# A change to a kernel

A Trainium2 kernel in raw Bass. Each change is traced through the code before it is run; then its result is given, and at the end why.

## The inputs

From the reference program:

~~~python
D_MODEL = 1024
BATCH = 1
SEQ = 1024
DEPTH = 1
DEC_BATCH = 8
DEC_SEQ = 16
PAST_LEN = 512
CHUNK = 64
H_M = 4
DH_M = 256
W_M = H_M * DH_M
H_F = 16
DH_F = 64
W_F = H_F * DH_F
Q_BLOCK = 128
D_PLE = 256
PEER_HEADS = 8
PEER_KEYS = 128
PEER_N = PEER_KEYS * PEER_KEYS
PEER_DQ = 256
PEER_TOPK = 16
PEER_BLOCK = 128
EPS = 1e-6
_IN_SIZES = (W_M, W_M, W_M, W_M, H_M, H_M, W_F, W_F, W_F, H_F, D_MODEL, D_MODEL)
IN_COLS = sum(_IN_SIZES)
kernel_name = 'hybrid_mlstm_fox_peer_stream_step'
_drawn_inputs = setup_inputs
def setup_inputs(seed: int = 0) -> dict:
    key = jax.random.key(seed)
    ks = jax.random.split(key, 32)
    nrm = lambda i, shape, s: jax.random.normal(ks[i], shape, jnp.float32) * s
    D = D_MODEL
    return {
        'x_prompt': nrm(0, (BATCH, SEQ, D), 1.0),
        'x_sample': nrm(1, (DEC_BATCH, DEC_SEQ, D), 1.0),
        'p_prompt': nrm(2, (DEPTH, BATCH, SEQ, D_PLE), 1.0),
        'p_sample': nrm(3, (DEPTH, DEC_BATCH, DEC_SEQ, D_PLE), 1.0),
        'cache_fox_k': nrm(4, (DEPTH, DEC_BATCH, PAST_LEN, H_F, DH_F), 1.0),
        'cache_fox_v': nrm(5, (DEPTH, DEC_BATCH, PAST_LEN, H_F, DH_F), 1.0),
        'cache_fox_logf': jax.nn.log_sigmoid(3.0 + nrm(6, (DEPTH, DEC_BATCH, PAST_LEN, H_F), 0.5)),
        'state_mlstm_C': nrm(7, (DEPTH, DEC_BATCH, H_M, DH_M, DH_M), 0.1),
        'state_mlstm_n': nrm(8, (DEPTH, DEC_BATCH, H_M, DH_M), 0.1),
        'state_mlstm_m': nrm(9, (DEPTH, DEC_BATCH, H_M), 1.0),
        'norm_mix': 1.0 + nrm(10, (DEPTH, D), 0.02),
        'w_in': nrm(11, (DEPTH, D, IN_COLS), D ** -0.5),
        'mlstm_b_i': nrm(12, (DEPTH, H_M), 0.1),
        'mlstm_b_f': 3.0 + nrm(13, (DEPTH, H_M), 0.5),
        'fox_b_f': 3.0 + nrm(14, (DEPTH, H_F), 0.5),
        'w_br_m': nrm(15, (DEPTH, W_M, D), W_M ** -0.5),
        'w_br_f': nrm(16, (DEPTH, W_F, D), W_F ** -0.5),
        'w_out': nrm(17, (DEPTH, D, D), D ** -0.5),
        'norm_ffn': 1.0 + nrm(18, (DEPTH, D), 0.02),
        'peer_w_q': nrm(19, (DEPTH, D, PEER_HEADS * PEER_DQ), D ** -0.5),
        'peer_keys1': nrm(20, (DEPTH, PEER_HEADS, PEER_KEYS, PEER_DQ // 2), (PEER_DQ // 2) ** -0.5),
        'peer_keys2': nrm(21, (DEPTH, PEER_HEADS, PEER_KEYS, PEER_DQ // 2), (PEER_DQ // 2) ** -0.5),
        'peer_u': nrm(22, (DEPTH, PEER_N, D), D ** -0.5),
        'peer_v': nrm(23, (DEPTH, PEER_N, D), PEER_HEADS ** -0.5),
        'norm_ple': 1.0 + nrm(24, (DEPTH, D), 0.02),
        'w_ple_gate': nrm(25, (DEPTH, D, D), D ** -0.5),
        'w_ple_proj': nrm(26, (DEPTH, D_PLE, D), D_PLE ** -0.5),
        'norm_final': 1.0 + nrm(27, (D,), 0.02),
    }
def setup_inputs(seed=0):
    import zlib
    import numpy as np
    out = dict(_drawn_inputs(seed))
    spreads = {}
    factors = {'cache_fox_logf': 4.277, 'norm_ffn': 2.698, 'norm_ple': 48.406, 'norm_final': 9.698}
    for name, (base, spread) in spreads.items():
        noise = np.random.default_rng([zlib.crc32(name.encode()), seed]).standard_normal(out[name].shape)
        drawn = base * np.exp(spread * noise) if base else spread * noise
        out[name] = __import__('jax').numpy.asarray(drawn.astype(out[name].dtype))
    for name, factor in factors.items():
        out[name] = (out[name] * factor).astype(out[name].dtype)
    return out
~~~

## The kernel

This version passes the check below. Parts that the changes do not touch are left out, as marked.

~~~python
from contextlib import ExitStack
import concourse.bass as bass
from concourse import mybir
F32 = mybir.dt.float32
U32 = mybir.dt.uint32
ALU = mybir.AluOpType
ACT = mybir.ActivationFunctionType
AX = mybir.AxisListType
P = 128
D = 1024
KD = D // P
SEQ, NSEQ, DSEQ, PAST = 1024, 8, 16, 512
# ... lines 13 to 16 left out
H_F, DF = 16, 64
# ... lines 18 to 36 left out
class Stage:
# ... lines 38 to 49 left out
    def sb(self, name, shape, dt=F32):
        return self.ctx.enter_context(self.nc.sbuf_tensor(f"{self.tag}_{name}", shape, dt))
    def ps(self, name, shape):
        return self.ctx.enter_context(self.nc.psum_tensor(f"{self.tag}_psum_{name}", shape, F32))
# ... lines 54 to 56 left out
    def pool_sem(self, name):
        return self.ctx.enter_context(self.nc.semaphore(f"{self.tag}_{name}"))
    def sems(self, names):
        return [self.sem(n) for n in names.split()]
# ... lines 61 to 65 left out
class Constants:
    def __init__(self, K, st):
        self.K = K
        self.filled, self.ident_cut, self.shaped, self.cut, self.reduced = st.sems(
            "filled ident_cut shaped cut reduced")
    def pool(self, pool):
        K = self.K
        pool.memset(K["ident"][:], 0.0).then_inc(self.filled, 1)
# ... lines 74 to 80 left out
        blocks = lambda t: t[:].rearrange("p (n j) -> p n j", n=NSEQ)
# ... lines 82 to 113 left out
class Norm:
    XB = 4
    def __init__(self, K, st, x, g_cols, nt, dest):
        self.K, self.x, self.g_cols, self.nt, self.dest = K, x, g_cols, nt, dest
# ... lines 118 to 120 left out
        self.half = [st.ps(f"half{h}", [P, 512]) for h in range(2)]
        self.gain_in, self.squared, self.meaned, self.rooted, self.inverted, self.normed, self.turned, self.stored = (
            st.sems("gain_in squared meaned rooted inverted normed turned stored"))
# ... lines 124 to 178 left out
def stage_front(nc, K, x, g_cols, aT, aT_later, w_in, z):
    with Stage(nc, "proj0") as st:
        U, nt = 3, FIRST
        STEPS = CHUNKS * nt
# ... lines 183 to 188 left out
        summed, read = st.sems("summed read")
# ... lines 190 to 238 left out
        def _(act):
# ... lines 240 to 242 left out
            for j in range(STEPS):
# ... lines 244 to 246 left out
                act.copy(zs[:, j % SLOTS, :], acc[j % SLOTS][:, 0:CW]).then_inc(read, 1)
# ... lines 248 to 266 left out
def stage_project(nc, K, aT, w_in, z, t0, nt, ex, g0, g1, sc, late):
    with Stage(nc, f"proj{t0}") as st:
        U = 3
        STEPS = CHUNKS * nt
# ... lines 271 to 279 left out
        summed, read = st.sems("summed read")
# ... lines 281 to 284 left out
        block = st.ctx.enter_context(nc.Block())
# ... lines 286 to 319 left out
        def _(act):
            for j in range(STEPS):
# ... lines 322 to 324 left out
                act.copy(zs[:, j % SLOTS, :], acc[j % SLOTS][:, 0:CW]).then_inc(read, 1)
# ... lines 326 to 340 left out
def eye_times(dve, K, out, cols, heads):
    return dve.tensor_tensor(out, K["ident"][:].unsqueeze(1).to_broadcast([P, heads, P]), bc(cols, [P, heads, P]),
                             ALU.mult)
class FoxPrompt:
    def __init__(self, nc, K, st, z, T, b0, b1):
        self.K, self.T, self.b0, self.b1 = K, T, b0, b1
        NB = self.NB = b1 - b0
        self.STEPS = H_F * NB
        self.W = b1 * P
        self.SBUFS = 2 if self.W <= 512 else 1
        self.zr = z[P:TOK, :].rearrange("(t p) n -> p t n", p=P)
        self.q, self.k, self.v = (st.sb(n, [P, 2, w, P]) for n, w in (("fq", NB), ("fk", b1), ("fv", b1)))
        self.qT, self.kT = st.sb("fqT", [DF + 1, 2, NB * P]), st.sb("fkT", [DF + 1, 2, b1 * P])
# ... lines 354 to 363 stand in the diff
        self.groups += [(self.k, self.kT, c, min(4, b1 - c), 1.0) for c in range(0, b1, 4)]
        assert len(self.groups) <= NB
        order = [("head", 0, g) for g in range(len(self.groups))]
        for s in range(self.STEPS + 1):
            order += [("head", hd, g) for hd, g in self.heads_at(s)]
            if s >= 1:
                order += [("prob", s - 1, r) for r in range(self.rounds(s - 1))]
        self.use = {key: n for n, key in enumerate(order)}
# ... lines 372 to 377 left out
    def heads_at(self, s):
        hd, g = s // self.NB + 1, s % self.NB
        return [(hd, g)] if hd < H_F and g < len(self.groups) else []
    def blocks(self, s):
        return self.b0 + s % self.NB + 1
    def rounds(self, s):
        return (self.blocks(s) + 3) // 4
    def score_bank(self, s):
        at = s % self.SBUFS * 512
        return self.s_ps[:, at:at + self.blocks(s) * P]
# ... lines 388 to 393 left out
    def sp_v(self, sp, i):
        if i >= 2:
            sp.wait_ge(self.mixed, (2 * i - 2) * self.NB)
        c = C_VF + i * P
        sp.dma_start(self.v[:, i % 2], self.zr[:, 0:self.b1, c:c + P]).then_inc(self.v_in[i % 2], 16)
    def sp_ck(self, sp, hd):
        if hd >= 2:
            sp.wait_ge(self.scored, (hd - 1) * self.NB)
        sp.dma_start(self.kT[DF:DF + 1, hd % 2, :], self.T["nck"][hd:hd + 1, 0:self.W]).then_inc(self.ck_in[hd % 2], 16)
    def sp_y(self, sp, i):
        sp.wait_ge(self.y_ready, (2 * i + 2) * self.NB)
# ... lines 405 to 414 left out
    def sp_step(self, sp, s):
        hd, b = divmod(s, self.NB)
        if b == 0 and 1 <= hd and hd + 1 < H_F:
            self.sp_ck(sp, hd + 1)
        if b == 1 and hd % 2 == 0 and hd >= 2 and hd < H_F:
            self.sp_y(sp, hd // 2 - 1)
            if hd // 2 + 1 < H_F // 2:
                self.sp_v(sp, hd // 2 + 1)
        if b == self.NB - 1 and hd % 2 == 0 and hd // 2 + 2 < H_F // 2:
            self.sp_qk(sp, hd // 2 + 2)
    def sp_last(self, sp):
        self.sp_y(sp, H_F // 2 - 1)
        for s in range(2):
            sp.wait_ge(self.y_out[s], H_F // 4 * 16)
    def pe_head(self, pe, hd, g):
# ... lines 430 to 432 left out
            pe.wait_ge(self.qk_in[i % 2], (i // 2 + 1) * 32)
        b = self.claim(pe, "head", hd, g)
        for c in range(n):
            mm = pe.transpose(b[0:DF, c * P:(c + 1) * P], src[:, i % 2, c0 + c, e * DF:(e + 1) * DF],
                              self.K["ident"][:])
        mm.then_inc(self.t_full, 1)
# ... lines 439 to 445 stand in the diff
        if s >= self.SBUFS:
            pe.wait_ge(self.expd, s - self.SBUFS + 1)
        out, n = self.score_bank(s), self.blocks(s) * P
        for c in range(0, n, 512):
            w = min(512, n - c)
            pe.matmul(out[:, c:c + w], self.qT[:, hd % 2, b * P:(b + 1) * P], self.kT[:, hd % 2, c:c + w],
                      start=True, stop=(c + w != n))
        pe.matmul(out[:, n - P:n], self.K["ident"][:], self.K["mask"][:], start=False, stop=True).then_inc(self.scored, 1)
    def pe_turn(self, pe, s, r):
        pe.wait_ge(self.expd, s + 1)
        b = self.claim(pe, "prob", s, r)
        for c in range(4 * r, min(4 * r + 4, self.blocks(s))):
            mm = pe.transpose(b[:, (c - 4 * r) * P:(c - 4 * r + 1) * P], self.prob[:, s % 2, c * P:(c + 1) * P],
                              self.K["ident"][:])
        mm.then_inc(self.t_full, 1)
    def pe_mix(self, pe, s, r):
        hd = s // self.NB
        i, e = divmod(hd, 2)
        n = self.blocks(s)
        pe.wait_ge(self.t_free, self.use["prob", s, r] + 1)
        if r == 0:
            pe.wait_ge(self.v_in[i % 2], (i // 2 + 1) * 16)
# ... lines 468 to 478 stand in the diff
        if s >= 2:
            dve.wait_ge(self.expd, s - 1)
        dve.tensor_reduce(self.nmax[:, s % 2:s % 2 + 1], self.score_bank(s), AX.X, ALU.max, negate=True
                          ).then_inc(self.maxed, 1)
    def dve_y(self, dve, s):
        hd, b = divmod(s, self.NB)
        i, e = divmod(hd, 2)
# ... lines 486 to 495 stand in the diff
        act.wait_ge(self.t_full, self.use["head", hd, g] + 1)
        if hd >= 2:
            act.wait_ge(self.scored, (hd - 1) * self.NB)
        act.mul(dst[0:DF, hd % 2, c0 * P:(c0 + n) * P], self.turns("head", hd, g)[0:DF, 0:n * P], scale).then_inc(self.t_free, 1)
    def act_exp(self, act, s):
        act.wait_ge(self.maxed, s + 1)
# ... lines 502 to 504 left out
        act.activation(self.prob[:, s % 2, 0:self.blocks(s) * P], self.score_bank(s), ACT.Exp,
                       bias=self.nmax[:, s % 2:s % 2 + 1], accum_out=self.total[:, s % 2:s % 2 + 1]).then_inc(self.expd, 1)
    def act_probs(self, act, s, r):
        n = min(4, self.blocks(s) - 4 * r)
        act.wait_ge(self.t_full, self.use["prob", s, r] + 1)
        if s >= 1:
            act.wait_ge(self.mixed, s)
        act.copy(self.probT[:, 4 * r * P:(4 * r + n) * P], self.turns("prob", s, r)[:, 0:n * P]).then_inc(self.t_free, 1)
class MlstmPrompt:
# ... lines 514 to 517 left out
    def __init__(self, nc, K, st, z, gates, C, m, T, c0, c1):
        H, DA = H_M, DM + 1
        self.nc, self.K, self.z, self.gates, self.C, self.m, self.T, self.c0, self.c1 = nc, K, z, gates, C, m, T, c0, c1
# ... lines 521 to 528 left out
        self.den, self.inv = st.sb("mden", [P, 1]), st.sb("minv", [P, 1])
        self.bank = [st.ps(f"m{n}", [P, 512]) for n in range(self.BANKS)]
        self.full = [st.sem(f"m_full{n}") for n in range(self.BANKS)]
        self.free = [st.sem(f"m_free{n}") for n in range(self.BANKS)]
        (self.set_up, self.q_in, self.k_in, self.v_in, self.o_in, self.gates_in, self.x_set, self.dx_set, self.chain,
         self.m_set, self.e1_set, self.dm_set, self.last_set, self.e2_set, self.w1_set, self.w2_set, self.wd_set,
         self.mixed, self.inter_set, self.kw_set, self.c_set, self.y_head, self.o_set, self.y_out, self.outs) = st.sems(
# ... lines 536 to 539 left out
    def group(self, c, name, h=0):
        at = {"sum": 0, "q0": 1, "q1": 2, "k0": 3, "k1": 4, "rows": 5, "last": 6, "rows_m": 7, "s": 8,
# ... lines 542 to 553 left out
    def rows(self, c):
        t = self.c0 + 1 + c
        return slice(t * P, (t + 1) * P)
# ... lines 557 to 590 left out
    def pe_slot(self, pe, c, k):
        K, H, DA = self.K, H_M, DM + 1
        if k == 1:
# ... lines 594 to 596 left out
            pe.matmul(b[:, 0:H], K["tri"][:], self.g8[:, H:2 * H], start=True, stop=True
                      ).then_inc(self.full[n % self.BANKS], 1)
        if k in (2, 3):
            src, come = ((self.q, self.q_in), (self.k, self.k_in))[k - 2]
            pe.wait_ge(come, c * 16 + 16)
            for j in range(2):
                n = self.group(c, ("q0", "q1", "k0", "k1")[2 * (k - 2) + j])
                b = self.claim(pe, n)
                for i in range(4):
                    mm = pe.transpose(b[:, i * P:(i + 1) * P], src[:, (4 * j + i) * P:(4 * j + i + 1) * P], K["ident"][:])
                mm.then_inc(self.full[n % self.BANKS], 1)
        if k in (4, 6):
            if k == 6:
                n = self.group(c, "last")
                b = self.claim(pe, n)
                pe.wait_ge(self.m_set, c + 1)
                pe.matmul(b[:, 0:2 * H], K["last"][:], self.Mm[:], start=True, stop=True
                          ).then_inc(self.full[n % self.BANKS], 1)
            name, ready, ones, d, mask = (("rows", self.dx_set, "ones", self.dx, "mask") if k == 4 else
                                          ("rows_m", self.dm_set, "negones", self.dM, "maskT"))
# ... lines 617 to 619 left out
            pe.matmul(b[:], K[ones][:], d[:].rearrange("p h t -> p (h t)"), start=True, stop=False)
            for h in range(H):
                mm = pe.matmul(b[:, h * P:(h + 1) * P], K["ident"][:], K[mask][:], start=False, stop=(h == H - 1))
# ... lines 623 to 633 left out
        if k >= 10 and k < 26 and k % 4 == 2:
            h = (k - 10) // 4
            if h == 0:
                pe.wait_ge(self.mixed, c + 1)
# ... lines 638 to 681 left out
    def dve_slot(self, dve, c, k):
        K, H, DA = self.K, H_M, DM + 1
# ... lines 684 to 699 left out
        if k == 5:
# ... lines 701 to 705 left out
            if c >= 1:
                self.wait_full(dve, self.group(c - 1, "last"))
# ... lines 708 to 710 left out
            dve.tensor_tensor(self.Mm[:, H:2 * H], self.b[:], self.Mm[:, 0:H], ALU.add).then_inc(self.m_set, 1)
# ... lines 712 to 727 left out
        if k == 9:
# ... lines 729 to 733 left out
            dve.tensor_tensor(self.A[:].rearrange("p h t -> p (h t)"), self.at(n)[:],
                              self.wD[:].rearrange("p h t -> p (h t)"), ALU.mult).then_inc(self.mixed, 1)
            dve.wait_ge(self.mixed, c + 1)
            dve.sem_inc(self.free[n % self.BANKS], 1)
            self.dve_kw(dve, c, 0)
        if k >= 11 and k < 26 and k % 4 == 3:
# ... lines 740 to 743 left out
            dve.tensor_tensor(self.num[:], self.at(n)[:, 0:DA], self.inter[:], ALU.add).then_inc(self.free[n % self.BANKS], 1)
# ... lines 745 to 759 left out
        if k >= 13 and k < 26 and k % 4 == 1:
            h = (k - 13) // 4
            for j in range(2):
                n = self.group(c, ("c0", "c1")[j], h)
                self.wait_full(dve, n)
                dve.scalar_tensor_tensor(out=self.C[:, 2 * h + j, :], in0=self.C[:, 2 * h + j, :], scalar=self.w2[:, h:h + 1],
                                         in1=self.at(n)[:, 0:DA], op0=ALU.mult, op1=ALU.add).then_inc(self.c_set, 1)
# ... lines 767 to 769 left out
    def act_slot(self, act, c, k):
# ... lines 771 to 785 left out
        if k == 7:
            n = self.group(c, "rows_m")
            self.wait_full(act, n)
            if c >= 1:
                act.wait_ge(self.mixed, c)
# ... lines 791 to 815 left out
class Gates:
    def __init__(self, K, st, z, bias, cache_lf, gates, ck_last, T, t0, nt, fx):
        self.K, self.z, self.bias, self.cache_lf, self.gates, self.ck_last, self.T = (
            K, z, bias, cache_lf, gates, ck_last, T)
# ... lines 820 to 823 left out
        self.rows, self.tiles = slice(t0 * P, (t0 + nt) * P), slice(t0, t0 + nt)
        self.f = gates[:, self.tiles, H_M:NG]
        if t0 == 0:
            self.b, self.e = st.sb("gb", [P, NG]), st.sb("ge", [P, nt, NG - H_M])
            self.one, self.lfT = st.sb("gone", [P, PAST + DSEQ]), st.sb("glfT", [H_F, nt * P])
            self.ck, self.nck = st.sb("gck", [H_F, NP]), st.sb("gnck", [H_F, NP])
            self.cs, self.csum, self.ncs = (st.sb(n, [P, PAST + DSEQ]) for n in ("gcs", "gcsum", "gncs"))
        else:
            self.b = fx.probT[:, 0:NG]
            self.e = fx.probT[:, P:P + nt * (NG - H_M)].rearrange("p (t g) -> p t g", t=nt)
            flat = fx.prob[:].rearrange("p s w -> p (s w)")
            self.one, self.lfT = flat[0:H_F, 0:nt * P], flat[0:H_F, nt * P:2 * nt * P]
            self.ck, self.nck = fx.y[:].rearrange("p s b d -> p (s b d)")[0:H_F, 0:NP], self.lfT
        (self.z_in, self.cache_in, self.biased, self.folded, self.expd, self.logd, self.ready, self.turned, self.copied,
         self.rows_out, self.new_in, self.summed, self.nck_out, self.outs) = st.sems(
# ... lines 839 to 851 left out
    def sp_rest(self, sp):
# ... lines 853 to 857 left out
        if self.t0 == 0:
# ... lines 859 to 861 left out
            for n in range(NSEQ):
                sp.dma_start(self.cs[n * H_F:(n + 1) * H_F, PAST:], T["lfT"][:, n * DSEQ:(n + 1) * DSEQ]
# ... lines 864 to 869 left out
    def dve_first(self, dve):
        gates, tiles = self.gates, self.tiles
        one = self.one[0:H_F, 0:self.NP]
        dve.memset(self.one[:], 1.0).then_inc(self.biased, 1)
        dve.wait_ge(self.z_in, 48)
        dve.tensor_tensor(gates[:, tiles, :], gates[:, tiles, :], self.b[:].unsqueeze(1).to_broadcast([P, self.nt, NG]),
                          ALU.add).then_inc(self.biased, 1)
        dve.wait_ge(self.biased, 2)
        dve.scalar_tensor_tensor(out=self.e[:], in0=self.f, scalar=-1.0, in1=self.f, op0=ALU.mult, op1=ALU.min
                                 ).then_inc(self.folded, 1)
# ... lines 880 to 883 left out
        dve.tensor_copy(self.lfT[:], self.tp[0:H_F, 0:self.nt * P]).then_inc(self.copied, 1)
        dve.wait_ge(self.copied, 1)
        dve.tensor_tensor_scan(self.ck[:], one, self.lfT[:, (self.p0 - self.t0) * P:],
                               0.0 if self.t0 == 0 else self.ck_last[:], ALU.mult, ALU.add).then_inc(self.summed, 1)
# ... lines 888 to 890 left out
    def dve_last(self, dve):
        if self.t0 == 0:
            dve.wait_ge(self.cache_in, 16)
            dve.wait_ge(self.new_in, 16 * NSEQ)
            dve.tensor_tensor_scan(self.csum[:], self.one[:, 0:PAST + DSEQ], self.cs[:], 0.0, ALU.mult, ALU.add
# ... lines 896 to 898 left out
    def act_first(self, act):
        act.wait_ge(self.folded, 1)
# ... lines 901 to 903 left out
    def pe_turn(self, pe):
        pe.wait_ge(self.ready, 1)
        for t in range(self.nt):
            mm = pe.transpose(self.tp[0:H_F, t * P:(t + 1) * P], self.gates[:, self.t0 + t, 2 * H_M:NG], self.K["ident"][:])
# ... lines 908 to 912 left out
def stage_attend(nc, K, z, bias, cache_lf, gates, ck_last, C, m, T, b0, b1, ex=None, g0=0, g1=0):
    with Stage(nc, f"att{b0}") as st:
        fx = FoxPrompt(nc, K, st, z, T, b0, b1)
# ... lines 916 to 918 left out
        STEPS = fx.STEPS
        PER_STEP = ml.SLOTS * (b1 - b0) // STEPS
        assert PER_STEP == 2
        slot = lambda s, half: divmod(2 * s + half, ml.SLOTS)
        def hosted(s, half):
            return ex.units(g0, g1, 2 * s + half, 2 * STEPS) if ex and s < STEPS else []
        block = st.ctx.enter_context(nc.Block())
        @block.sync
        def _(sp):
# ... lines 928 to 935 left out
            for s in range(STEPS):
                fx.sp_step(sp, s)
                for half in range(2):
                    ml.sp_step(sp, *slot(s, half))
                    for g, unit in hosted(s, half):
# ... lines 941 to 943 left out
            ga.sp_last(sp)
            if ex:
                ex.rows_end(sp, g1)
        @block.tensor
        def _(pe):
            for g in range(len(fx.groups)):
# ... lines 950 to 967 stand in the diff
        def _(act):
            for g in range(len(fx.groups)):
# ... lines 970 to 981 stand in the diff
                    fx.act_exp(act, s)
                for g, unit in hosted(s, 0):
                    ex.act_unit(act, g, unit)
                if s < STEPS:
                    ml.act_slot(act, *slot(s, 1))
                for g, unit in hosted(s, 1):
# ... lines 988 to 1013 left out
class FoxSample:
    S = PAST + DSEQ
    ST = PAST // P
    STEPS = 2 * NSEQ
    PAIR = 2 * DSEQ
    def __init__(self, nc, K, st, z, T):
        self.K, self.T, self.z = K, T, z
# ... lines 1021 to 1023 left out
        self.vn, self.ck = st.sb("svn", [DSEQ, 2, W_F]), st.sb("sck", [H_F, 2, self.S])
        self.kn, self.qd = st.sb("skn", [P, 2, KD, DSEQ]), st.sb("sqd", [P, 2, 2, 4, 2 * DSEQ])
        self.prob, self.probT = st.sb("sprob", [P, 2, self.S]), st.sb("sprobT", [P, 5 * P])
        self.nmax, self.total, self.inv = (st.sb(n, [P, 2]) for n in ("snmax", "stotal", "sinv"))
        self.y = st.sb("sy", [P, 2, 2 * DF])
        self.s_ps, self.t_ps, self.y_ps = st.ps("ss", [P, 1024]), st.ps("st", [P, 512]), st.ps("sy", [P, 512])
        (self.zeroed, self.qk_in, self.t_full, self.t_free, self.placed, self.scored, self.maxed, self.expd,
         self.inverted, self.mixed, self.y_ready) = st.sems(
# ... lines 1032 to 1042 left out
    def sp_v(self, sp, n):
        if n == 1:
            sp.wait_ge(self.t_full, 4)
        if n >= 2:
            sp.wait_ge(self.mixed, 2 * n - 2)
        sp.dma_start(self.vc[:, n % 2], self.T["cache_v"][n].rearrange("(c p) s -> p c s", p=P)).then_inc(
            self.vc_in[n % 2], 16)
        sp.dma_start(self.vn[:, n % 2], self.z[n * DSEQ:(n + 1) * DSEQ, C_VF:C_FF]).then_inc(self.vc_in[n % 2], 16)
# ... lines 1051 to 1064 left out
    def pool_y(self, pool, s):
        n, f = divmod(s, 2)
        pool.wait_ge(self.y_ready, s + 1)
        for h in range(8):
            c = W_M + (8 * f + h) * DF
            pool.dma_start(self.T["ycat"][n * DSEQ:(n + 1) * DSEQ, c:c + DF],
                           self.y[h * DSEQ:(h + 1) * DSEQ, f, h % 2 * DF:(h % 2 + 1) * DF]).then_inc(self.y_out[f], 16)
# ... lines 1072 to 1074 left out
    def pe_first(self, pe):
        pe.wait_ge(self.qk_in, 32)
        for g in range(4):
# ... lines 1078 to 1080 left out
            for c in range(4):
                at = (g % 2 * 4 + c) * P
                mm = pe.transpose(self.t_ps[:, c * P:(c + 1) * P], src[:, at:at + P], self.K["ident"][:])
            mm.then_inc(self.t_full, 1)
    def pe_scores(self, pe, s):
# ... lines 1086 to 1092 left out
        sel = self.K["headsel"][:, f].rearrange("p h q -> p (h q)")
        old, new = self.s_ps[:, 0:PAST], self.s_ps[:, PAST:self.S]
        for p in range(4):
            at = slice(self.PAIR * p, self.PAIR * (p + 1))
            pe.matmul(old[at], self.qd[:, b, f, p, :], self.kc[:, b, 4 * f + p, :], start=True, stop=False)
        for p in range(4):
            at = slice(self.PAIR * p, self.PAIR * (p + 1))
# ... lines 1100 to 1102 left out
        pe.matmul(new, self.K["ident"][:], self.K["masknew"][:], start=False, stop=True).then_inc(self.scored, 1)
    def pe_turn(self, pe, s, r):
        pe.wait_ge(self.expd, s + 1)
        pe.wait_ge(self.t_free, self.use(s, r))
        if r == 0:
            for c in range(self.ST):
                mm = pe.transpose(self.t_ps[:, c * P:(c + 1) * P], self.prob[:, s % 2, c * P:(c + 1) * P], self.K["ident"][:])
        else:
            mm = pe.transpose(self.t_ps[0:DSEQ, 0:P], self.prob[:, s % 2, PAST:self.S], self.K["ident"][:])
        mm.then_inc(self.t_full, 1)
    def pe_mix(self, pe, s):
# ... lines 1114 to 1118 left out
        if s >= 1:
            pe.wait_ge(self.y_ready, s)
        W = 2 * DF
        for c in range(self.ST):
            for p in range(4):
                at, cols = slice(self.PAIR * p, self.PAIR * (p + 1)), slice(f * 512 + p * W, f * 512 + (p + 1) * W)
                pe.matmul(self.y_ps[at, 0:W], self.probT[:, c * P + at.start:c * P + at.stop], self.vc[:, b, c, cols],
                          start=(c == 0), stop=False)
        for p in range(4):
            at, cols = slice(self.PAIR * p, self.PAIR * (p + 1)), slice(f * 512 + p * W, f * 512 + (p + 1) * W)
            mm = pe.matmul(self.y_ps[at, 0:W], self.probT[0:DSEQ, self.ST * P + at.start:self.ST * P + at.stop],
                           self.vn[:, b, cols], start=False, stop=True)
        mm.then_inc(self.mixed, 1)
# ... lines 1132 to 1136 left out
    def dve_place(self, dve, n):
# ... lines 1138 to 1141 left out
        for f in range(2):
            for e in range(2):
                dve.tensor_copy(self.qd[e * DF:(e + 1) * DF, b, f, :, e * DSEQ:(e + 1) * DSEQ],
                                self.qT[e * DF:(e + 1) * DF, 4 * f:4 * f + 4, t]).then_inc(self.placed, 1)
# ... lines 1146 to 1152 left out
    def dve_y(self, dve, s):
        n, f = divmod(s, 2)
        dve.wait_ge(self.expd, s + 1)
        dve.reciprocal(self.inv[:, f:f + 1], self.total[:, f:f + 1]).then_inc(self.inverted, 1)
        dve.wait_ge(self.inverted, s + 1)
        dve.wait_ge(self.mixed, s + 1)
        if n >= 1:
            dve.wait_ge(self.y_out[f], n * 8 * 16)
        dve.tensor_scalar(self.y[:, f, :], self.y_ps[:, 0:2 * DF], self.inv[:, f:f + 1], None, ALU.mult
                          ).then_inc(self.y_ready, 1)
# ... lines 1163 to 1175 left out
    def act_probs(self, act, s, r):
        act.wait_ge(self.t_full, self.use(s, r) + 1)
        if r == 0:
            if s >= 1:
                act.wait_ge(self.mixed, s)
            act.copy(self.probT[:, 0:PAST], self.t_ps[:]).then_inc(self.t_free, 1)
        else:
            act.copy(self.probT[0:DSEQ, PAST:PAST + P], self.t_ps[0:DSEQ, 0:P]).then_inc(self.t_free, 1)
class MlstmSample:
# ... lines 1185 to 1188 left out
    def __init__(self, nc, K, st, z, gates, T):
        H, DA, N = H_M, DM + 1, NSEQ
        self.K, self.z, self.gates, self.T = K, z, gates, T
# ... lines 1192 to 1200 left out
        self.x, self.b, self.rmax, self.m, self.den, self.inv = (
            st.sb(n, [P, 1]) for n in ("nx", "nb", "nrmax", "nm", "nden", "ninv"))
# ... lines 1203 to 1207 left out
        self.bank = [st.ps(f"n{n}", [P, 512]) for n in range(self.BANKS)]
        self.full = [st.sem(f"n_full{n}") for n in range(self.BANKS)]
        self.free = [st.sem(f"n_free{n}") for n in range(self.BANKS)]
        (self.set_up, self.state_in, self.z_in, self.c_cols, self.gates_in, self.x_set, self.dx_set, self.chain, self.m_set,
         self.e1_set, self.dm_set, self.e2_set, self.w1_set, self.w2_set, self.wd_set, self.wp_set, self.placed, self.mixed,
         self.inter_set, self.kw_set, self.c_set, self.y_head, self.o_set, self.y_out, self.outs) = st.sems(
# ... lines 1214 to 1219 left out
        at = {"sum": 0, "t": 1, "rows": 2, "last": 3, "rows_m": 4, "s": 5, "wp": 6, "n1": 7, "n2": 8, "c0": 9, "c1": 10}[name]
# ... lines 1221 to 1266 left out
    def sp_last(self, sp):
# ... lines 1268 to 1272 left out
        sp.dma_start(self.T["mm_s"], self.m_new[0:P:DSEQ, :]).then_inc(self.outs, 16)
        sp.wait_ge(self.outs, 32)
    def pe_slot(self, pe, i, k):
        K, DA, N = self.K, DM + 1, NSEQ
# ... lines 1277 to 1311 left out
        if k == 9:
# ... lines 1313 to 1318 left out
            pe.wait_ge(self.mixed, i + 1)
# ... lines 1320 to 1354 left out
    def dve_slot(self, dve, i, k):
        K, DA, N = self.K, DM + 1, NSEQ
# ... lines 1357 to 1375 left out
        if k == 4:
# ... lines 1377 to 1380 left out
            if i >= 1:
                self.wait_full(dve, self.group(i - 1, "last"))
# ... lines 1383 to 1385 left out
            dve.tensor_tensor(self.Mm[:, 1:2], self.b[:], self.Mm[:, 0:1], ALU.add).then_inc(self.m_set, 1)
# ... lines 1387 to 1402 left out
        if k == 8:
# ... lines 1404 to 1410 left out
            halves = self.qT[:].rearrange("p j (g e t) -> p j g e t", e=2, t=DSEQ)
# ... lines 1412 to 1419 left out
            dve.tensor_tensor(self.A[:], self.at(n)[:, 0:P], self.wD[:], ALU.mult).then_inc(self.mixed, 1)
            dve.wait_ge(self.mixed, i + 1)
# ... lines 1422 to 1430 left out
        if k == 11:
# ... lines 1432 to 1434 left out
            dve.tensor_tensor(self.num[:], self.at(n)[:, 0:DA], self.inter[:], ALU.add).then_inc(self.free[n % self.BANKS], 1)
# ... lines 1436 to 1446 left out
        if k >= 13 and k < 29 and k % 2 == 1:
            s = (k - 13) // 2
            for j in range(2):
                n = self.group(i, ("c0", "c1")[j], s)
                self.wait_full(dve, n)
                dve.scalar_tensor_tensor(out=C[:, s, j, :], in0=C[:, s, j, :], scalar=self.wc[:, s:s + 1],
                                         in1=self.at(n)[:, 0:DA], op0=ALU.mult, op1=ALU.add).then_inc(self.c_set, 1)
# ... lines 1454 to 1461 left out
    def act_slot(self, act, i, k):
# ... lines 1463 to 1477 left out
        if k == 6:
            n = self.group(i, "rows_m")
            self.wait_full(act, n)
            if i >= 1:
                act.wait_ge(self.mixed, i)
# ... lines 1483 to 1506 left out
        fx = FoxSample(nc, K, st, z, T)
        ml = MlstmSample(nc, K, st, z, gates, T)
        STEPS = fx.STEPS
# ... lines 1510 to 1585 left out
class Choice:
# ... lines 1587 to 1589 left out
    def __init__(self, K, st, sc, scratch, idx, gate, best, where, wheref):
        NB = 2 * PH
        self.K, self.sc, self.scratch, self.idx, self.gate = K, sc, scratch, idx, gate
# ... lines 1593 to 1601 left out
        self.chain, self.sc_read, self.shifted, self.expd, self.chosen = st.sems(
# ... lines 1603 to 1681 left out
        at = slice(tile * EXPERTS, (tile + 1) * EXPERTS)
# ... lines 1683 to 1717 left out
def stage_route(nc, K, x, z, gain_row, w_br_m, w_br_f, w_out, w_q, keys, idx, gate, T, tiles, sc):
    t0, nt = min(tiles), len(tiles)
    with Stage(nc, f"rt{t0}") as st:
# ... lines 1721 to 1724 left out
        yc, yT, gz = st.sb("yc", [P, 2 * D]), st.sb("yT", [P, 2 * KD, P]), st.sb("gz", [P, 2 * D])
# ... lines 1726 to 1733 left out
        bank = [st.ps(f"b{n}", [P, 512]) for n in range(RING)]
        s_ps = st.ps("s", [P, NB * PKEYS])
        (kg_in, ramp_set, y_in, g_in, x_in, gated, merged, squared, meaned, rooted, inverted, xp_set, scored,
         s_out) = st.sems(
# ... lines 1738 to 1918 left out
        def _(act):
            def take(n, dst):
                wait_full(act, n)
                act.copy(dst.rearrange("p c t -> p (c t)"), bank[n % RING][:]).then_inc(free[n % RING], 1)
# ... lines 1923 to 1952 left out
            def scores_out(t):
# ... lines 1954 to 1956 left out
                act.copy(sc[:].rearrange("p b k -> p (b k)"), s_ps[:]).then_inc(s_out, 1)
# ... lines 1958 to 1976 left out
        def _(dve):
            def merge(t, g):
# ... lines 1979 to 1988 left out
                else:
# ... lines 1990 to 1992 left out
                    dve.tensor_tensor(mg[:, c], mg[:, c], gz[:, f], ALU.add).then_inc(merged, 1)
            def add(t, g):
# ... lines 1995 to 2002 left out
                dve.tensor_tensor(h[:, c], bank[n % RING][:], xt[:, c], ALU.add).then_inc(free[n % RING], 1)
            def mean(t):
                dve.wait_ge(squared, t + 1)
                dve.tensor_scalar(ms, ss, 1.0 / D, EPS, ALU.mult, ALU.add).then_inc(meaned, 1)
# ... lines 2007 to 2051 left out
class Experts:
# ... lines 2053 to 2056 left out
    def __init__(self, nc, K, ctx, tile0, nt, idx, gate, uv_tab, T, by_pool=False):
        def sb(name, shape, dt=F32):
            return ctx.enter_context(nc.sbuf_tensor(f"ex{tile0}_{name}", shape, dt))
        def sem(name):
            return ctx.enter_context(nc.semaphore(f"ex{tile0}_{name}"))
        G = self.G
        self.K, self.idx, self.gate, self.uv_tab, self.T = K, idx, gate, uv_tab, T
# ... lines 2064 to 2098 left out
    def dve_end(self, dve, t):
# ... lines 2100 to 2102 left out
        dve.tensor_tensor(self.sum[:], self.acc[:, 0, :], self.acc[:, 1, :], ALU.add).then_inc(self.joined, 1)
    def dve_unit(self, dve, g, unit):
# ... lines 2105 to 2110 left out
        if unit < G:
# ... lines 2112 to 2116 left out
            dve.tensor_tensor_reduce(self.uv[:, slot, 0:D], self.uv[:, slot, 0:D], self.xp[:], 1.0, 0.0, ALU.mult,
                                     ALU.add, self.dot[:, g % 2, j:j + 1]).then_inc(self.dotted, 1)
# ... lines 2119 to 2125 left out
        else:
# ... lines 2127 to 2132 left out
            dve.scalar_tensor_tensor(out=self.acc[:, j % 2, :], in0=self.uv[:, slot, D:2 * D],
                                     scalar=self.wt[:, g % 2, j:j + 1], in1=self.acc[:, j % 2, :],
                                     op0=ALU.mult, op1=ALU.add).then_inc(self.added, 1)
# ... lines 2136 to 2139 left out
    def act_tile(self, act, t):
# ... lines 2141 to 2143 left out
        act.copy(self.xp[:], self.x_next[:]).then_inc(self.xp_set, 1)
# ... lines 2145 to 2147 left out
        act.copy(self.acc[:, 0, :], self.h_next[:]).then_inc(self.acc_set, 1)
# ... lines 2149 to 2194 left out
class Dense:
# ... lines 2196 to 2200 left out
    def __init__(self, nc, K, st, t0, idx, gate, ud, vd, T):
        self.K, self.t0, self.idx, self.gate, self.ud, self.vd, self.T = K, t0, idx, gate, ud, vd, T
# ... lines 2203 to 2212 left out
        (self.iota_set, self.split, self.x_in, self.h_in, self.turned, self.turned_out, self.one1,
         self.spread, self.cleared, self.kept, self.begun, self.scored, self.geluted, self.weighed, self.mixed,
         self.out_set, self.out_done) = st.sems(
# ... lines 2216 to 2246 left out
    def sp_v(self, sp, c, q, fresh):
        if not fresh:
            sp.wait_ge(self.mixed, c - 3)
# ... lines 2250 to 2290 left out
        at = self.idx[:, self.t0 * EXPERTS:(self.t0 + DENSE) * EXPERTS]
# ... lines 2292 to 2309 left out
    def dve_weigh(self, dve, c):
# ... lines 2311 to 2313 left out
        if c >= 4:
            dve.wait_ge(self.mixed, c - 3)
# ... lines 2316 to 2340 left out
    def act_out(self, act):
        act.wait_ge(self.mixed, CH)
        for t in range(DENSE):
            act.copy(self.big[:, t, :], self.banks[t][:]).then_inc(self.out_set, 1)
# ... lines 2345 to 2375 left out
        at = q % 2 * 512
# ... lines 2377 to 2380 left out
    def pe_mix(self, pe, c, q, last):
# ... lines 2382 to 2387 left out
        mm.then_inc(self.mixed, 1)
# ... lines 2389 to 2419 left out
        after = {ROUND * UNITS * (q + 1) // BLK - 1: q for q in range(BLK)}
# ... lines 2421 to 2480 left out
def stage_ple(nc, K, g_cols, w_gate, w_proj, gain_row, pT, T, t0, nt):
    with Stage(nc, f"ple{t0}") as st:
# ... lines 2483 to 2490 left out
        (gain_in, wg_in, wp_in, gb_in, squared, meaned, rooted, inverted, normed, turned, turned_out, gated,
         projected, sig_set, scaled, h3_set, squared3, meaned3, rooted3, inverted3, y_set) = st.sems(
# ... lines 2493 to 2497 left out
        block = st.ctx.enter_context(nc.Block())
        rows = lambda i: slice((t0 + i) * P, (t0 + i + 1) * P)
# ... lines 2500 to 2525 left out
        def _(act):
            def front(i):
# ... lines 2528 to 2544 left out
            front(0)
            for i in range(nt):
                if i + 1 < nt:
                    front(i + 1)
                back(i)
        @block.tensor
        def _(pe):
            def turn(i):
# ... lines 2553 to 2555 left out
                for k in range(KD):
                    mm = pe.transpose(t_ps[:, k * P:(k + 1) * P], en[:, k * P:(k + 1) * P], K["ident"][:])
# ... lines 2558 to 2582 left out
        def _(dve):
            def front(i):
                dve.wait_ge(squared, i + 1)
                dve.tensor_scalar(ms[:, 0:1], ss[:, 0:1], 1.0 / D, EPS, ALU.mult, ALU.add).then_inc(meaned, 1)
# ... lines 2587 to 2595 left out
            def back(i):
# ... lines 2597 to 2603 left out
                dve.tensor_tensor(h3[:], h[:, i % 2, :], sg[:, i % 2, :], ALU.add).then_inc(h3_set, 1)
                dve.wait_ge(squared3, i + 1)
                dve.tensor_scalar(ms[:, 1:2], ss[:, 1:2], 1.0 / D, EPS, ALU.mult, ALU.add).then_inc(meaned3, 1)
# ... lines 2607 to 2614 left out
            front(0)
            dve.wait_ge(gb_in, 16)
            for i in range(nt):
                if i + 1 < nt:
                    front(i + 1)
                back(i)
def trunk_kernel(nc, A, O):
# ... lines 2622 to 2624 left out
    T.update(
        lfT=scratch("lfT", (H_F, P)),
        nck=scratch("nck", (H_F, SEQ)),
        ncs=scratch("ncs", (NSEQ, H_F, PAST + DSEQ)),
        ycat=scratch("ycat", (TOK, W_M + W_F)),
        h=scratch("h", (TOK, D)),
        xp=scratch("xp", (TOK, D)),
        h2=scratch("h2", (TOK, D)),
        W=scratch("W", (NBLK, P, DENSE * P, BLK)),
        cache_kT=A["cache_kT"], cache_v=A["cache_v"], C0=A["C0"], n0=A["n0"], m0=A["m0"],
    )
# ... lines 2636 to 2645 stand in the diff
        idx, gate = sb("idx", [P, NT * EXPERTS + Experts.G], U32), sb("gate", [P, NT * EXPERTS])
        K["ramp"] = sb("ramp", [P, TOPK])
        def right(name, shape):
            return nc.sbuf_tensor(name, shape, F32, side="right")
        def route(tiles, sc):
            stage_route(nc, K, A["x"], z, A["norm_ffn"], A["w_br_m"], A["w_br_f"], A["w_out"], A["w_q"], A["keys"], idx, gate,
                        T, tiles, sc)
        with ExitStack() as front:
            fsb = lambda name, shape: front.enter_context(nc.sbuf_tensor(name, shape, F32))
            gates, ck_last = fsb("gates", [P, NT, NG]), fsb("ck_last", [H_F, 1])
# ... lines 2656 to 2665 stand in the diff
            with ExitStack() as rings:
                ex = Experts(nc, K, rings, 0, HOSTED, idx, gate, A["uv"], T)
                stage_project(nc, K, aT_later, A["w_in"], z, FIRST, NT - FIRST, ex, 0, EARLY, sc_0, FIRST - 1)
                scores_0.close()
                later.close()
                stage_attend(nc, K, z, A["gate_bias"], A["cache_lf"], gates, ck_last, C, m, T, FIRST - 1, PT, ex, EARLY, ex.GROUPS)
            sc_3 = ctx.enter_context(right("sc_3", [P, 2 * PH, PKEYS]))
            route([6, 7, 8, 3, 4, 5], sc_3)
        with ExitStack() as rings:
# ... lines 2675 to 2677 left out
_OUTS = dict(y=(TOK, D), fox_k=(TOK, W_F), fox_v=(TOK, W_F), fox_lf=(TOK, H_F),
             mC_p=(H_M, DM, DM), mn_p=(P, 2 * H_M), mm_p=(1, H_M),
             mC_s=(NSEQ, H_M, DM, DM), mn_s=(P, NSEQ * H_M * 2), mm_s=(NSEQ, H_M))
def kernel(**inputs):
# ... lines 2682 to 2684 left out
    I = {k: np.asarray(v) for k, v in inputs.items()}
# ... lines 2686 to 2688 left out
    laid = dict(
        x=np.concatenate([I["x_sample"].reshape(-1, D), I["x_prompt"].reshape(SEQ, D)]),
        pT=c(np.concatenate([I["p_sample"].reshape(NSEQ * DSEQ, -1), I["p_prompt"].reshape(SEQ, -1)]).T),
        norm_mix=cols(I["norm_mix"]), w_in=slices(I["w_in"][0], CW),
        gate_bias=np.concatenate([I["mlstm_b_i"], I["mlstm_b_f"], I["fox_b_f"]], axis=1),
        cache_lf=c(I["cache_fox_logf"][0].transpose(0, 2, 1).reshape(NSEQ * H_F, PAST)),
# ... lines 2695 to 2718 left out
    def both(a, *tail):
        return a[P:].reshape(1, 1, SEQ, *tail), a[:P].reshape(1, NSEQ, DSEQ, *tail)
    y_p, y_s = both(g["y"], D)
    k_p, k_s = both(g["fox_k"], H_F, DF)
    v_p, v_s = both(g["fox_v"], H_F, DF)
    l_p, l_s = both(g["fox_lf"], H_F)
# ... lines 2725 to 2728 left out
~~~

## The check

Each version is built for the chip and then run in the instruction-level simulator with its race detector on. The run must end, and the outputs must be finite and agree with the reference within bounds. A version can fail by a data race, a semaphore race, a deadlock, NaN or inf, wrong values, a read of memory that it has not written, or a refusal by the build. The simulator fills memory that was never written with NaN and refuses most reads of bytes that still belong to an earlier tile.

## Change 1, to the kernel above

~~~diff
--- before.py
+++ after.py
@@ -354,10 +354,13 @@
         self.prob, self.probT = st.sb("fprob", [P, 2, self.W]), st.sb("fprobT", [P, self.W])
         self.nmax, self.total, self.inv = (st.sb(n, [P, 2]) for n in ("fnmax", "ftotal", "finv"))
         self.y = st.sb("fy", [P, 2, NB, P])
+        self.yT, self.fold = st.sb("fyT", [P, 2, P]), st.sb("ffold", [P, DF])
         self.s_ps, self.y_ps = st.ps("fs", [P, 1024]), st.ps("fy", [P, 512])
         self.t_bank = [st.ps(f"ft{n}", [P, 512]) for n in range(2)]
+        self.yT_ps, self.sum_ps = self.y_ps[:, 0:P], self.y_ps[:, P:P + DF]
         (self.ones_set, self.t_full, self.t_free, self.scored, self.maxed, self.expd, self.inverted, self.mixed,
-         self.y_ready) = st.sems("f_ones_set f_t_full f_t_free f_scored f_maxed f_expd f_inverted f_mixed f_y_ready")
+         self.y_ready, self.y_copied, self.folded) = st.sems(
+            "f_ones_set f_t_full f_t_free f_scored f_maxed f_expd f_inverted f_mixed f_y_ready f_y_copied f_folded")
         self.qk_in, self.ck_in, self.v_in, self.y_out = (
             [st.sem(f"f_{n}{s}") for s in range(2)] for n in ("qk_in", "ck_in", "v_in", "y_out"))
         self.groups = [(self.q, self.qT, c, min(4, NB - c), DF ** -0.5) for c in range(0, NB, 4)]
@@ -439,7 +442,7 @@
     def pe_scores(self, pe, s):
         hd, b = divmod(s, self.NB)
         if s == 0:
-            pe.wait_ge(self.ones_set, 1)
+            pe.wait_ge(self.ones_set, 2)
         if b == 0:
             pe.wait_ge(self.t_free, self.use["head", hd, len(self.groups) - 1] + 1)
             pe.wait_ge(self.ck_in[hd % 2], (hd // 2 + 1) * 16)
@@ -468,11 +471,27 @@
             if s >= 1:
                 pe.wait_ge(self.y_ready, s)
         for c in range(4 * r, min(4 * r + 4, n)):
-            mm = pe.matmul(self.y_ps[:, 0:DF], self.probT[:, c * P:(c + 1) * P],
-                           self.v[:, i % 2, c, e * DF:(e + 1) * DF], start=(c == 0), stop=(c == n - 1))
+            half = slice(c % 2 * DF, (c % 2 + 1) * DF)
+            mm = pe.matmul(self.yT_ps[half, :], self.v[:, i % 2, c, e * DF:(e + 1) * DF],
+                           self.probT[:, c * P:(c + 1) * P], start=(c < 2), stop=(c >= n - 2))
         if r == self.rounds(s) - 1:
             mm.then_inc(self.mixed, 1)
+    def halves(self, s):
+        return slice(0, DF if self.blocks(s) == 1 else P)
+    def act_y(self, act, s):
+        act.wait_ge(self.mixed, s + 1)
+        if s >= 2:
+            act.wait_ge(self.folded, s - 1)
+        at = self.halves(s)
+        act.copy(self.yT[at, s % 2, :], self.yT_ps[at, :]).then_inc(self.y_copied, 1)
+    def pe_fold(self, pe, s):
+        pe.wait_ge(self.y_copied, s + 1)
+        at = self.halves(s)
+        pe.matmul(self.sum_ps, self.yT[at, s % 2, :], self.fold[at, :], start=True, stop=True
+                  ).then_inc(self.folded, 1)
     def dve_first(self, dve):
+        dve.tensor_tensor(self.fold[:], self.K["ident"][:, 0:DF], self.K["ident"][:, DF:P], ALU.add
+                          ).then_inc(self.ones_set, 1)
         dve.memset(self.qT[DF:DF + 1, :, :], 1.0).then_inc(self.ones_set, 1)
     def dve_max(self, dve, s):
         dve.wait_ge(self.scored, s + 1)
@@ -486,10 +505,10 @@
         dve.wait_ge(self.expd, s + 1)
         dve.reciprocal(self.inv[:, s % 2:s % 2 + 1], self.total[:, s % 2:s % 2 + 1]).then_inc(self.inverted, 1)
         dve.wait_ge(self.inverted, s + 1)
-        dve.wait_ge(self.mixed, s + 1)
+        dve.wait_ge(self.folded, s + 1)
         if i >= 2:
             dve.wait_ge(self.y_out[i % 2], i // 2 * 16)
-        dve.tensor_scalar(self.y[:, i % 2, b, e * DF:(e + 1) * DF], self.y_ps[:, 0:DF], self.inv[:, s % 2:s % 2 + 1],
+        dve.tensor_scalar(self.y[:, i % 2, b, e * DF:(e + 1) * DF], self.sum_ps, self.inv[:, s % 2:s % 2 + 1],
                           None, ALU.mult).then_inc(self.y_ready, 1)
     def act_head(self, act, hd, g):
         _, dst, c0, n, scale = self.groups[g]
@@ -950,18 +969,21 @@
                 fx.pe_head(pe, 0, g)
             ga.pe_turn(pe)
             ga.pe_scores(pe)
-            for s in range(STEPS + 1):
+            for s in range(STEPS + 2):
                 if s < STEPS:
                     fx.pe_scores(pe, s)
+                if s >= 2:
+                    fx.pe_fold(pe, s - 2)
+                if s < STEPS:
                     for hd, g in fx.heads_at(s):
                         fx.pe_head(pe, hd, g)
                     ml.pe_slot(pe, *slot(s, 0))
-                if s >= 1:
+                if 1 <= s <= STEPS:
                     for r in range(fx.rounds(s - 1)):
                         fx.pe_turn(pe, s - 1, r)
                 if s < STEPS:
                     ml.pe_slot(pe, *slot(s, 1))
-                if s >= 1:
+                if 1 <= s <= STEPS:
                     for r in range(fx.rounds(s - 1)):
                         fx.pe_mix(pe, s - 1, r)
         @block.scalar
@@ -970,12 +992,14 @@
                 fx.act_head(act, 0, g)
             ga.act_first(act)
             ga.act_probs(act)
-            for s in range(STEPS + 1):
+            for s in range(STEPS + 2):
+                if s >= 2:
+                    fx.act_y(act, s - 2)
                 if s < STEPS:
                     for hd, g in fx.heads_at(s):
                         fx.act_head(act, hd, g)
                     ml.act_slot(act, *slot(s, 0))
-                if s >= 1:
+                if 1 <= s <= STEPS:
                     for r in range(fx.rounds(s - 1)):
                         fx.act_probs(act, s - 1, r)
                 if s < STEPS:
@@ -2636,10 +2660,8 @@
     with ExitStack() as ctx:
         def sb(name, shape, dt=F32):
             return ctx.enter_context(nc.sbuf_tensor(name, shape, dt))
-        K = {n: sb(n, [P, P]) for n in ("ident", "ones", "negones", "mask", "maskT", "tri", "bmask", "bmaskT", "btri",
-                                        "last", "blast")}
+        K = {n: sb(n, [P, P]) for n in ("ident", "ones", "negones", "mask", "maskT", "tri", "last")}
         K["pick"], K["inblock"] = sb("pick", [P, NSEQ]), sb("inblock", [P, NSEQ])
-        K["headsel"] = sb("headsel", [H_F, 2, 8, DSEQ])
         K["masknew"] = sb("masknew", [P, DSEQ])
         K["onesrow"] = sb("onesrow", [1, P])
         K["passed"] = ctx.enter_context(nc.semaphore("passed"))
@@ -2656,10 +2678,15 @@
             C, m = fsb("C", [P, 2 * H_M, DM + 1]), fsb("m", [P, H_M])
             later = front.enter_context(ExitStack())
             aT_later = later.enter_context(nc.sbuf_tensor("aT_later", [P, KD, (NT - FIRST) * P], F32, side="right"))
+            sample = front.enter_context(ExitStack())
+            for n in ("bmask", "bmaskT", "btri", "blast"):
+                K[n] = sample.enter_context(right(n, [P, P]))
+            K["headsel"] = sample.enter_context(right("headsel", [H_F, 2, 8, DSEQ]))
             with nc.sbuf_tensor("aT", [P, KD, FIRST * P], F32) as aT:
                 stage_front(nc, K, A["x"], A["norm_mix"], aT, aT_later, A["w_in"], z)
             stage_attend(nc, K, z, A["gate_bias"], A["cache_lf"], gates, ck_last, C, m, T, 0, FIRST - 1)
             stage_sample(nc, K, z, gates, T)
+            sample.close()
             scores_0 = front.enter_context(ExitStack())
             sc_0 = scores_0.enter_context(right("sc_0", [P, 2 * PH, PKEYS]))
             route([0, 1, 2], sc_0)
~~~

### Trace

1. The hunks in order.
- `FoxPrompt.__init__`: new SBUF `yT` [128,2,128] and `fold` [128,64]; PSUM views `yT_ps = y_ps[:, 0:128]` and `sum_ps = y_ps[:, 128:192]`, both in the single bank `y_ps`; semaphores `y_copied`, `folded`.
- `pe_scores`: waits `ones_set` >= 2.
- `pe_mix`: operands swapped; output goes to `yT_ps[half]`, with `half` by parity of `c`; `start=(c < 2)`, `stop=(c >= n - 2)`. New `halves`, `act_y`, `pe_fold`. `dve_first` builds `fold`.
- `dve_y`: waits `folded`, reads `sum_ps`.
- PE loop: runs to STEPS+2, `pe_fold(s-2)` after `pe_scores(s)`.
- ACT loop: runs to STEPS+2, `act_y(s-2)` first in the trip.
- `trunk_kernel`: five sample constants leave `K`'s long-lived set, are allocated on the right side, and are freed after `stage_sample`.

2. Shapes and arithmetic. The mix takes lhsT `v` [128 keys, 64] and rhs `probT` [128 keys, 128 queries], giving [64,128] at partition 0 or 64. The Trainium skill, "TensorE: Matmul & The Clock Gate", states that the output's start partition is the column tile, allowed at 0/32/64/96; both are legal. `fold[p,d]` is 1 where p = d or p = d+64. `pe_fold` gives sum[q,d] = yT[d,q] + yT[64+d,q], shape [128,64], matching `sum_ps`. With one block, `halves` is 0:64 and `fold[0:64]` is the identity, so the unwritten upper half is neither copied nor read.

3. Written-bits. Does one `start` spoil another group in the bank? The Trainium skill, "PSUM — Partial Sum Buffer", states that a start clears bits, not data, over the bank on the quadrants written only. c=0 clears quadrants 0-1, c=1 clears 2-3; the groups are independent. For n=3: c=0 starts, c=1 starts and stops, c=2 adds and stops. For n=8 each half has four terms. For n=1, c=0 both starts and stops. `pe_fold` clears all four quadrants, so its position matters. PE order: mix(0) ends trip 1, fold(0) is in trip 2, mix(1) ends trip 2. All rounds of one mix lie inside one trip, so no fold falls inside an open group.

4. Bank sharing between engines, which the same page forbids even at disjoint columns.
- mix(s) then `act_y(s)`: `act.wait_ge(self.mixed, s + 1)`.
- `act_y(s)` then fold(s): `pe.wait_ge(self.y_copied, s + 1)`.
- fold(s) then `dve_y(s)`: `dve.wait_ge(self.folded, s + 1)`.
- `dve_y(s)` then mix(s+1): `pe.wait_ge(self.y_ready, s)` with the index s+1.
- `dve_y(s)` then fold(s+1): fold(s+1) follows that same PE wait in program order.
The chain is strict, and mix(s+1) overwriting `yT_ps` is thereby after `act_y(s)`. SBUF `yT[s % 2]` is reread by fold(s-2), covered by `folded >= s - 1`. `fold` is covered by `ones_set >= 2` in `pe_scores(0)`, which precedes fold(0); two increments exist, so the wait needs both.

5. Deadlock between PE and ACT. `act_y(s-2)` opens ACT trip s and needs mix(s-2), at the end of PE trip s-1. That mix needs `act_probs(s-2)`, ACT trip s-1, already issued. fold(s-2) needs only `act_y(s-2)`, which is first in ACT trip s. `pe_scores(s)` before it needs `expd`, `t_free` and `ck_in` from earlier trips, as before. Last trips: trip STEPS holds mix(STEPS-1); trip STEPS+1 holds `act_y(STEPS-1)` and fold(STEPS-1). `folded` reaches STEPS. `hosted` returns an empty list for s >= STEPS. No cycle between these two engines.

6. Deadlock through DVE. The DVE loop is unchanged and left out (lines 988 to 1013). `dve_y(j)` formerly needed `mixed >= j+1`, the end of PE trip j+1; now it needs fold(j), early in PE trip j+2. Between those points PE issues only `pe_scores(j+2)`. Does that need DVE work placed after `dve_y(j)`? With SBUFS=2 it waits `expd >= j+1`, implied by `dve_y(j)` itself. With SBUFS=1 (second call, W=1024) it waits `expd >= j+2`, which needs `dve_max(j+1)`. `pe_turn(j)` and mix(j) sit in PE trip j+1, which also holds both `ml.pe_slot` halves of step j+1; the position of `dve_y(j)` against `dve_max(j+1)` is not printed. A second constraint: `act_exp(s)` has waits left out (502 to 504); `dve_y(j)` issues its reciprocal and `inverted` increment before the `folded` wait, so that increment is not delayed within the call. The printed lines show no cycle. The remaining risk is `dve_max(j+1)` standing after `dve_y(j)`, which cannot be decided from the printed code.

7. Later consumers of `mixed`. `sp_v` waits `mixed` for reuse of `v`; `v` is still read only by the mix. `act_probs` waits `mixed >= s` for `probT`, inside the step loop also read only by the mix. `sp_y` waits `y_ready`, unchanged. In `sp_step`, `sp_y(hd//2 - 1)` at b == 1 blocks SP until `y_ready >= hd*NB`, needing fold(hd*NB-1) in PE trip hd*NB+1 and `pe_scores(hd*NB+1)`, which has b=1 and waits for no DMA. The `ml` slots of trip hd*NB have their SP steps issued before. Closed for NB >= 2.

8. Gates aliasing. For t0 != 0, `Gates` borrows `fx.probT`, `fx.prob`, `fx.y`; none changes. `ga.tp` is defined in left-out lines. `ga.pe_turn` precedes the loop, and the first mix comes after scores that wait on `ck_in`, as in the old order; the first new write to `y_ps` is still mix(0).

9. Moved constants. They are allocated before `stage_front` is called, so `K[n]` exists when `Constants` writes them, provided that happens in `stage_front` (left out). Right side order: `aT_later`, the five constants, freed by `sample.close()`, then `sc_0`, closed before `later`; this is last in, first out. Is any of them read after the close? The printed `MlstmPrompt` lines use `tri`, `last`, `mask`, `maskT`, `ones`, `negones`, all kept. After `Constants`, `headsel` is read only in `FoxSample`. The `b` constants appear in no printed reader after `stage_sample`. `sc_0` takes these bytes in a later stage.

10. Space. Added per partition: `yT` 1024 bytes, `fold` 256, total 1280. Freed for the second `stage_attend`: 4 × 512 + 2·8·16·4 = 3072 bytes. That stage shrinks by 1792. The first call grows by 1280 with smaller NB and W and no expert rings. PSUM use is unchanged. The total cannot be formed.

11. Weighing. No fault is shown. The riskiest new access is the fold writing `sum_ps` in the bank that ACT and DVE read; it is closed by `pe.wait_ge(self.y_copied, s + 1)` and by the `y_ready` wait in `pe_mix`. The open item is the unprinted DVE order of step 6, which would give a deadlock. The forecast is a pass.

Verdict before the run: it passes the check (chance of passing: 72 in 100).

### Result

The version passed the check. It also gave the right result on a Trainium2 chip.

## Why change 1 passed

A near version failed with a data race:

~~~text
PsumBankConflict: PSUM bank conflict (core 0): PE WRITE(att0_psum_fy) and the earlier DVE READ(att0_psum_fy) both use PSUM bank 2, partitions 0-31, and nothing orders them: the earlier instruction is DVE instruction #77 and engine PE is only synchronized with DVE instructions through #74.
[cut]
~~~

From that version to this one:

~~~diff
--- before.py
+++ after.py
@@ -358,6 +358,5 @@
         self.s_ps, self.y_ps = st.ps("fs", [P, 1024]), st.ps("fy", [P, 512])
         self.t_bank = [st.ps(f"ft{n}", [P, 512]) for n in range(2)]
-        self.yT_ps = [self.y_ps[:, n * P:(n + 1) * P] for n in range(2)]
-        self.sum_ps = [self.y_ps[:, 2 * P + n * DF:2 * P + (n + 1) * DF] for n in range(2)]
+        self.yT_ps, self.sum_ps = self.y_ps[:, 0:P], self.y_ps[:, P:P + DF]
         (self.ones_set, self.t_full, self.t_free, self.scored, self.maxed, self.expd, self.inverted, self.mixed,
          self.y_ready, self.y_copied, self.folded) = st.sems(
@@ -470,9 +469,9 @@
         if r == 0:
             pe.wait_ge(self.v_in[i % 2], (i // 2 + 1) * 16)
-            if s >= 2:
-                pe.wait_ge(self.y_copied, s - 1)
+            if s >= 1:
+                pe.wait_ge(self.y_ready, s)
         for c in range(4 * r, min(4 * r + 4, n)):
             half = slice(c % 2 * DF, (c % 2 + 1) * DF)
-            mm = pe.matmul(self.yT_ps[s % 2][half, :], self.v[:, i % 2, c, e * DF:(e + 1) * DF],
+            mm = pe.matmul(self.yT_ps[half, :], self.v[:, i % 2, c, e * DF:(e + 1) * DF],
                            self.probT[:, c * P:(c + 1) * P], start=(c < 2), stop=(c >= n - 2))
         if r == self.rounds(s) - 1:
@@ -485,11 +484,9 @@
             act.wait_ge(self.folded, s - 1)
         at = self.halves(s)
-        act.copy(self.yT[at, s % 2, :], self.yT_ps[s % 2][at, :]).then_inc(self.y_copied, 1)
+        act.copy(self.yT[at, s % 2, :], self.yT_ps[at, :]).then_inc(self.y_copied, 1)
     def pe_fold(self, pe, s):
         pe.wait_ge(self.y_copied, s + 1)
-        if s >= 2:
-            pe.wait_ge(self.y_ready, s - 1)
         at = self.halves(s)
-        pe.matmul(self.sum_ps[s % 2], self.yT[at, s % 2, :], self.fold[at, :], start=True, stop=True
+        pe.matmul(self.sum_ps, self.yT[at, s % 2, :], self.fold[at, :], start=True, stop=True
                   ).then_inc(self.folded, 1)
     def dve_first(self, dve):
@@ -512,5 +509,5 @@
         if i >= 2:
             dve.wait_ge(self.y_out[i % 2], i // 2 * 16)
-        dve.tensor_scalar(self.y[:, i % 2, b, e * DF:(e + 1) * DF], self.sum_ps[s % 2], self.inv[:, s % 2:s % 2 + 1],
+        dve.tensor_scalar(self.y[:, i % 2, b, e * DF:(e + 1) * DF], self.sum_ps, self.inv[:, s % 2:s % 2 + 1],
                           None, ALU.mult).then_inc(self.y_ready, 1)
     def act_head(self, act, hd, g):
~~~

The new risk is that four accesses share the one bank `y_ps`: the mix (`yT_ps`), `act_y`, `pe_fold` (`sum_ps`) and `dve_y`. The deciding rule is in the Trainium skill, "PSUM — Partial Sum Buffer": two engines on one bank and quadrant collide even at disjoint columns. The message applies the same unit: bank 2, partitions 0-31.

This version runs the four in a strict chain through `mixed`, `y_copied`, `folded` and `y_ready`. The weakest link is held by `pe.wait_ge(self.y_ready, s)` in `pe_mix`, kept from the original kernel. It makes mix(s) wait for `dve_y(s-1)`, and fold(s) follows that wait on PE.

The near version double-buffered by columns inside the bank and replaced that line with `pe.wait_ge(self.y_copied, s - 1)`, which waits on ACT and not on `dve_y`. There fold(0) releases `dve_y(0)`, reading columns 256:320, while mix(1), later in the same PE trip and with no such wait at s=1, writes columns 128:256 from partition 0. That is likely the pair reported; the message names only PE WRITE and DVE READ #77 on `att0_psum_fy`. Its `pe.wait_ge(self.y_ready, s - 1)` in `pe_fold` covers only `dve_y(s-2)`, leaving fold(s) against `dve_y(s-1)` without a direct wait as well (the message does not name that pair).

The trace in hindsight. Step 4 decided it: it treated `y_ps` as one bank and tied `dve_y(s)` to mix(s+1) and fold(s+1) through the `y_ready` wait. 

Step 6 was incomplete: `dve_y(j)` also waits, through `act_y(j)`, for all of ACT trip j+1, including `act_exp(j+1)` and so `dve_max(j+1)`, for either value of SBUFS. Step 11 named the fold as riskiest; the near version likely failed on the mix.

Steps 6, 8 and 9 rested on left-out lines: the DVE loop, `ga.tp`, and the writers and readers of the moved constants. The pass and the chip run settle these doubts and the space total left unformed in step 10.

To carry over. When a change puts a second PSUM view into a bank already in use, list every engine's access to that bank and find a wait between each consecutive pair across engines. Alternating columns inside one bank and quadrant does not allow a wait between two engines to be relaxed.
